# A change to a kernel

A Trainium2 kernel in raw Bass. Each change is traced through the code before it is run; then its result is given, and at the end why.

## The inputs

From the reference program:

~~~python
D_MODEL = 1024
BATCH = 1
SEQ = 2048
DEPTH = 1
MIX_WIDTH = D_MODEL
GLA_HEADS = 4
GLA_DV = (MIX_WIDTH // 2) // GLA_HEADS
GLA_DK = GLA_DV // 2
GLA_GATE_RANK = 16
GLA_GATE_NORM = 16.0
GLA_CHUNK = 16
RET_HEADS = 4
RET_DK = (MIX_WIDTH // 2) // RET_HEADS
RET_DV = RET_DK
RET_CHUNK = 128
ROPE_BASE = 10000.0
N_EXPERTS = 32
TOP_K = 4
D_EXPERT = D_MODEL
SWIGLU_LIMIT = 7.0
SWIGLU_ALPHA = 1.702
EPS = 1e-6
GLA_QK = GLA_HEADS * GLA_DK
GLA_VW = GLA_HEADS * GLA_DV
RET_QK = RET_HEADS * RET_DK
RET_VW = RET_HEADS * RET_DV
MIX_IN = 2 * GLA_QK + 2 * GLA_VW + GLA_GATE_RANK + 2 * RET_QK + 2 * RET_VW
kernel_name = 'hymba_gla_retnet_moe_adaln'
_drawn_inputs = setup_inputs
def setup_inputs(seed: int = 0) -> dict:
    key = jax.random.key(seed)
    ks = jax.random.split(key, 24)
    f32 = jnp.float32
    L, D, E, F = DEPTH, D_MODEL, N_EXPERTS, D_EXPERT
    nrm = lambda k, shape, fan: jax.random.normal(k, shape, f32) * (fan ** -0.5)
    x = jax.random.normal(ks[0], (BATCH, SEQ, D), f32)
    c = jax.random.normal(ks[1], (BATCH, D), f32)
    positions = (jnp.arange(SEQ, dtype=jnp.int32)[None, :]
                 + jax.random.randint(ks[2], (BATCH, 1), 0, 1024, dtype=jnp.int32))
    return {
        'x': x,
        'c': c,
        'positions': positions,
        'w_ada': nrm(ks[3], (L, D, 6 * D), D),
        'b_ada': 0.02 * jax.random.normal(ks[4], (L, 6 * D), f32),
        'norm1': 1.0 + 0.05 * jax.random.normal(ks[5], (L, D), f32),
        'w_in': nrm(ks[6], (L, D, MIX_IN), D),
        'w_gk2': nrm(ks[7], (L, GLA_GATE_RANK, GLA_QK), GLA_GATE_RANK),
        'b_gk': 0.1 * jax.random.normal(ks[8], (L, GLA_QK), f32),
        'gla_onorm': 1.0 + 0.05 * jax.random.normal(ks[9], (L, GLA_DV), f32),
        'ret_onorm': 1.0 + 0.05 * jax.random.normal(ks[10], (L, RET_DV), f32),
        'w_out': nrm(ks[11], (L, MIX_WIDTH, D), MIX_WIDTH),
        'norm2': 1.0 + 0.05 * jax.random.normal(ks[12], (L, D), f32),
        'w_router': nrm(ks[13], (L, D, E), D),
        'b_router': 0.01 * jax.random.normal(ks[14], (L, E), f32),
        'w_gu': nrm(ks[15], (L, E, D, 2 * F), D),
        'b_gu': 0.02 * jax.random.normal(ks[16], (L, E, 2 * F), f32),
        'w_down': nrm(ks[17], (L, E, F, D), F),
        'b_down': 0.02 * jax.random.normal(ks[18], (L, E, D), f32),
        'norm_f': 1.0 + 0.05 * jax.random.normal(ks[19], (D,), f32),
    }
def setup_inputs(seed=0):
    import zlib
    import numpy as np
    out = dict(_drawn_inputs(seed))
    spreads = {}
    factors = {'b_router': 2.673, 'b_gu': 6.905, 'b_down': 8.0}
    for name, (base, spread) in spreads.items():
        noise = np.random.default_rng([zlib.crc32(name.encode()), seed]).standard_normal(out[name].shape)
        drawn = base * np.exp(spread * noise) if base else spread * noise
        out[name] = __import__('jax').numpy.asarray(drawn.astype(out[name].dtype))
    for name, factor in factors.items():
        out[name] = (out[name] * factor).astype(out[name].dtype)
    return out
~~~

## The kernel

This version passes the check below. Parts that the changes do not touch are left out, as marked.

~~~python
from contextlib import ExitStack
import numpy as np
import concourse.bass as bass
from concourse import mybir
P = 128
F32 = mybir.dt.float32
F32R = mybir.dt.float32r
I32 = mybir.dt.int32
ALU = mybir.AluOpType
ACT = mybir.ActivationFunctionType
AX_X = mybir.AxisListType.X
D = 1024
S = 2048
NT = S // P
KD = D // P
# ... lines 16 to 18 left out
RH, RDK = 4, 128
# ... lines 20 to 29 left out
GT = 3
HALF, HR = GT, P // 2
SLOTS = GT + 1
# ... lines 33 to 35 left out
NG = (S * TOPK - E) // (GT * P) + E
# ... lines 37 to 262 left out
def projection_programs(nc, k, A, keep):
# ... lines 264 to 289 left out
    HALF = RDK // 2
# ... lines 291 to 476 left out
    def vector(dve):
# ... lines 478 to 505 left out
        def angles(n):
# ... lines 507 to 509 left out
            if n == 1:
                dve.wait_ge(pos_turned, 1)
                angle(nc.vector.tensor_copy(pos[:], mod_ps[:, 0:NT]))
                angle(nc.vector.tensor_tensor(red[:], pos[:].unsqueeze(2).to_broadcast([P, NT, HALF]),
                                              inv_freq[:].unsqueeze(1).to_broadcast([P, NT, HALF]), ALU.mult))
# ... lines 515 to 1122 left out
def routing_programs(nc, k, A, keep):
# ... lines 1124 to 1284 left out
    def vector(dve):
# ... lines 1286 to 1416 left out
        fin(nc.vector.tensor_scalar(col[:, 5:6], col[:, 5:6], float(GT), None, ALU.mult))
        fin(nc.vector.tensor_tensor(col[:, 6:7], of_full, col[:, 5:6], ALU.subtract))
        fin(nc.vector.tensor_scalar(table[:, 1:2], col[:, 6:7], float(GT), 0.0, ALU.min, ALU.max))
# ... lines 1420 to 1422 left out
        fin(nc.vector.scalar_tensor_tensor(out=table[:, 1:2], in0=col[:, 6:7], scalar=GT + 1.0, in1=table[:, 1:2],
# ... lines 1424 to 1486 left out
            nc.tensor.matmul(sm[:, E:2 * E], const("before"), mask[:], start=True, stop=True)
# ... lines 1488 to 1514 left out
        nc.tensor.matmul(sm[:, 0:E], turnedT[:, 2], const("before")[0:E, 0:E], start=True, stop=True)
        nc.tensor.matmul(sm[:, E:2 * E], turnedT[:, 1], const("before")[0:E, 0:E], start=True, stop=True)
# ... lines 1517 to 1523 left out
def expert_programs(nc, k, A, keep):
    const = keep["const"]
    NCH, NGU = 6, 4
    raw = pieces_of(keep["raw"])
    whi, wlo = ([keep["first"][:, part], keep["split"][:, part]] for part in range(2))
    ahi, alo = k.sb("a_hi", [P, SLOTS, KD, P], F32R), k.sb("a_lo", [P, GT, KD, P], F32R)
# ... lines 1530 to 1537 left out
    rec = k.sb("rec", [P, PLACES + GT, 2], I32)
# ... lines 1539 to 1557 left out
    def weighted_at(c, t):
        if t == HALF:
            return half_gu[:] if c == NGU + 1 else act_row[0:HR, HALF]
        return gu[:, 1] if c == NGU + 1 and t == 0 else act_row[:, t]
# ... lines 1562 to 1575 left out
    def place_in(w, after=0):
        return ((w >> 14) + after).with_bounds(min_val=0, max_val=PLACES - 1)
    class Group:
        def __init__(self, eng, g):
            self.word = load_word(eng, g)
            self.T, self.H = full_tiles(self.word), half_tiles(self.word)
            self.nT, self.nH = full_tiles(self.word, 3), half_tiles(self.word, 3)
            self.U = self.T + self.H
            self.half_at = self.T * self.H
            self.before = (self.word >> 6) & 255
            self.g = g
        def has(self, t):
            return self.H > 0 if t == HALF else self.T > t
        def chunk_tile(self, c, t):
            if t == HALF:
# ... lines 1591 to 1594 left out
        def pair_tile(self, q, t):
            if t == HALF:
                return self.before * 2 + self.U * (q + 1) + 1
            return self.before * 2 + self.U * q + (t + 2)
        def turn(self, t):
            return self.before + (self.T if t == HALF else t)
# ... lines 1601 to 1604 left out
    def sync(sp):
# ... lines 1606 to 1620 left out
        with sp.Fori(0, NG) as g:
            with sp.If(count > g):
# ... lines 1623 to 1630 left out
                with sp.If(G.nT > 0):
# ... lines 1632 to 1637 left out
    def gpsimd(pool):
# ... lines 1639 to 1646 left out
        nc.gpsimd.tensor_copy(next_token[:, 0:GT], rec[:, 0:GT, 0]).then_inc(next_set, 1)
# ... lines 1648 to 1652 left out
        nc.gpsimd.memset(xs[HR:P, HALF], 0.0).then_inc(pad_set, 1)
        nc.gpsimd.memset(act_row[HR:P, HALF], 0.0).then_inc(pad_set, 1)
# ... lines 1655 to 1657 left out
        for t in range(1, GT):
            with pool.If(first > t):
# ... lines 1660 to 1664 left out
        nc.gpsimd.tensor_copy(next_token[:, HALF:SLOTS], rec[:, bass.ds(place, 1), 0]).then_inc(next_set, 1)
        pool.wait_ge(next_set, 2)
        pool.sem_inc(wait_carrier, 1)
        with pool.If(half_tiles(first_word) > 0):
            pool.wait_ge(rows_in, full_tiles(first_word) * 16)
            pool.sem_inc(wait_carrier, 1)
            fetch_tile(HALF, HR)
# ... lines 1672 to 1674 left out
        with pool.Fori(0, NG) as g:
            with pool.If(count > g):
                G = Group(pool, g)
                next_word = load_word(pool, g + 1)
                with pool.If(G.nT > 0):
# ... lines 1680 to 1682 left out
                    nc.gpsimd.tensor_copy(next_token[:, 0:GT], rec[:, bass.ds(place, GT), 0]).then_inc(next_set, 1)
                    place = place_in(next_word, G.nT)
                    nc.gpsimd.tensor_copy(next_token[:, HALF:SLOTS], rec[:, bass.ds(place, 1), 0]).then_inc(next_set, 1)
                    pool.wait_ge(next_set, g * 2 + 4)
                    pool.sem_inc(wait_carrier, 1)
                    for t in range(GT):
                        with pool.If(G.nT > t):
                            fetch_tile(t)
                    with pool.If(G.nH > 0):
                        pool.wait_ge(rows_in, (G.before + G.U + G.nT) * 16)
                        pool.sem_inc(wait_carrier, 1)
                        fetch_tile(HALF, HR)
# ... lines 1695 to 1698 left out
                nc.gpsimd.tensor_copy(token[:, 0:GT], rec[:, bass.ds(place, GT), 0]).then_inc(token_set, 1)
                nc.gpsimd.tensor_copy(share[:, 0:GT], rec[:].bitcast(F32)[:, bass.ds(place, GT), 1]).then_inc(share_set, 1)
                place = place_in(G.word, G.T)
                nc.gpsimd.tensor_copy(token[:, HALF:SLOTS], rec[:, bass.ds(place, 1), 0]).then_inc(token_set, 1)
                nc.gpsimd.tensor_copy(share[:, HALF:SLOTS], rec[:].bitcast(F32)[:, bass.ds(place, 1), 1]).then_inc(share_set, 1)
                pool.wait_ge(token_set, g * 2 + 2)
                pool.sem_inc(wait_carrier, 1)
                for c in (NGU, NGU + 1):
                    for t in range(SLOTS):
                        with pool.If(G.has(t)):
                            rows = HR if t == HALF else P
                            pool.wait_ge(read_done, G.chunk_tile(c, t))
                            pool.sem_inc(wait_carrier, 1)
                            pool.indirect_dma_start(
                                out=keep["y"][c - NGU],
                                out_offset=bass.IndirectOffsetOnAxis(ap=token[0:rows, t:t + 1], axis=0),
                                in_=weighted_at(c, t), in_offset=None, compute_op=ALU.add).then_inc(y_out[c - NGU], 16)
    def scalar(act):
        act.wait_ge(rows_left, LEFT)
        listed = keep["places"].rearrange("(p q) c -> p q c", p=P)
        act.dma_start(rec[:, 0:GT], listed[:, 0:GT]).then_inc(rec_in, 16)
# ... lines 1720 to 1728 left out
        def rows_hi(turn, t):
            act.wait_ge(tx_done, turn + 2)
            n = HR if t == HALF else P
# ... lines 1732 to 1736 left out
        act.dma_start(rec[:, GT:PLACES], listed[:, GT:PLACES]).then_inc(rest_in, 16)
# ... lines 1738 to 1740 left out
        with act.Fori(0, NG) as g:
            with act.If(count > g):
                G = Group(act, g)
                nT = G.nT
                def activations_hi(q, t):
                    act.wait_ge(ta_done, G.pair_tile(q, t))
                    n = HR if t == HALF else P
                    nc.scalar.copy(ahi[:, t, 4 * q:4 * q + 4, 0:n], ta[:, :, 0:n]).then_inc(ahi_done, 1)
                def gate(q, t):
                    act.wait_ge(read_done, G.chunk_tile(2 * q, t))
                    out, gate_in = (act_row[0:HR, t], half_gu[:]) if t == HALF else (act_row[:, t], gu[:, t % 2])
                    nc.scalar.activation(out, gate_in, ACT.Silu, scale=SIG).then_inc(sg_done, 1)
                def own_rows_hi(t):
                    with act.If(G.T > t):
                        rows_hi(G.turn(t), t)
                def own_half_hi(after):
                    with act.If(G.half_at == after):
                        rows_hi(G.turn(HALF), HALF)
                for n in range(PIECES, 2 * PIECES + PIECES // 2):
                    if n % 2 == 0 and n // 2 - 1 <= GT:
                        t = n // 2 - 1
                        if t < GT:
# ... lines 1763 to 1765 left out
                for t in range(SLOTS):
                    with act.If(G.has(t)):
# ... lines 1768 to 1772 left out
                for t in range(SLOTS):
                    with act.If(G.has(t)):
# ... lines 1775 to 1777 left out
                for t in range(SLOTS):
                    with act.If(G.has(t)):
# ... lines 1780 to 1783 left out
                with act.If(nT > 0):
                    rows_hi(G.before + G.U, 0)
                for n in range(5 * PIECES + PIECES // 2, 6 * PIECES):
                    weights_hi(g, n, G.chunks_before(NGU))
                for t in range(1, SLOTS):
                    with act.If(G.has(t)):
                        activations_hi(1, t)
                for half in range(2):
                    with act.If(nT > 0):
                        for n in range(half * PIECES // 2, (half + 1) * PIECES // 2):
                            weights_hi(g + 1, n, G.chunks_before(NGU + 1))
                act.nop()
    def vector(dve):
# ... lines 1797 to 1816 left out
        def rows_lo(turn, t):
            n = HR if t == HALF else P
            for b in range(2):
                dve.wait_ge(xhi_done, turn * 2 + (b + 1))
                at = slice(4 * b, 4 * b + 4)
                out = xhi[:, t, at, HR:P] if t == HALF else xlo[:, t, at]
                nc.vector.tensor_tensor(out, tx[:, b, :, 0:n], xhi[:, t, at, 0:n], ALU.subtract).then_inc(xlo_done, 1)
        def join(G, c):
            dve.wait_ge(mm_done, G.chunk_tile(c, HALF))
            lo = acc[HR:P, bank(c, HALF)]
            if c < NGU:
# ... lines 1828 to 1831 left out
            dve.wait_ge(half_step, G.halves * 8 + (c + 1 if c < NGU else 2 * c - 3))
        def gate_bias(G, g, q, t):
            c = 2 * q
            if t == HALF:
# ... lines 1836 to 1838 left out
                else:
                    dve.wait_ge(act_done, G.pair_tile(0, HALF))
# ... lines 1841 to 1854 left out
            nc.vector.tensor_tensor(gu[:, t % 2], acc[:, bank(c, t)], bias[:, column(c):column(c) + N],
                                    ALU.add).then_inc(read_done, 1)
        def up_times_gate(G, q, t):
            c, u = 2 * q + 1, t % 2
            if t == HALF:
                dve.wait_ge(sg_done, G.pair_tile(q, t) - 1)
                join(G, c)
                nc.vector.scalar_tensor_tensor(out=half_gu[:], in0=acc[0:HR, bank(c, t)], scalar=1.0, in1=half_lo[:],
                                               op0=ALU.add, op1=ALU.add).then_inc(read_done, 1)
                dve.wait_ge(read_done, G.chunk_tile(c, t))
                nc.vector.tensor_scalar(half_gu[:], half_gu[:], LIMIT + 1.0, 1.0 - LIMIT, ALU.min, ALU.max
                                        ).then_inc(clip_step, 1)
                dve.wait_ge(clip_step, G.pair_tile(q, t) - 1)
                nc.vector.scalar_tensor_tensor(out=act_row[0:HR, t], in0=act_row[0:HR, t], scalar=float(MOST_GATE),
                                               in1=half_gu[:], op0=ALU.min, op1=ALU.mult).then_inc(act_done, 1)
                return
            dve.wait_ge(mm_done, G.chunk_tile(c, t))
            if t < 2:
                dve.wait_ge(sg_done, G.before * 2 + G.U * (q + 1))
            else:
                dve.wait_ge(act_done, G.pair_tile(q, t - 2))
            nc.vector.scalar_tensor_tensor(out=gu[:, u], in0=acc[:, bank(c, t)], scalar=1.0,
                                           in1=bias[:, column(c):column(c) + N], op0=ALU.add,
                                           op1=ALU.add).then_inc(read_done, 1)
            dve.wait_ge(read_done, G.chunk_tile(c, t))
            nc.vector.tensor_scalar(gu[:, u], gu[:, u], LIMIT + 1.0, 1.0 - LIMIT, ALU.min, ALU.max).then_inc(clip_step, 1)
            dve.wait_ge(clip_step, G.pair_tile(q, t) - 1)
            nc.vector.scalar_tensor_tensor(out=act_row[:, t], in0=act_row[:, t], scalar=float(MOST_GATE),
                                           in1=gu[:, u], op0=ALU.min, op1=ALU.mult).then_inc(act_done, 1)
        for b in range(2):
            dve.wait_ge(xhi_done, b + 1)
            nc.vector.tensor_tensor(xlo[:, 0, 4 * b:4 * b + 4], tx[:, b], xhi[:, 0, 4 * b:4 * b + 4],
                                    ALU.subtract).then_inc(xlo_done, 1)
        keep["first_weights_rest"]()
        dve.wait_ge(g2_in, 16)
        nc.vector.tensor_scalar(g2[:], g2[:], 1.0 / SIG, None, ALU.mult).then_inc(g2_set, 1)
        dve.wait_ge(g2_set, 1)
        count = field(dve, 0, COUNT, NG)
        with dve.Fori(0, NG) as g:
            with dve.If(count > g):
                G = Group(dve, g)
                G.halves = field(dve, g, HALVES, E)
                nT = G.nT
                def activations_lo(q, t):
                    s = slice(4 * q, 4 * q + 4)
                    dve.wait_ge(ahi_done, G.pair_tile(q, t) - 1)
                    out, n = (ahi[:, t, s, HR:P], HR) if t == HALF else (alo[:, t, s], P)
                    nc.vector.tensor_tensor(out, ta[:, :, 0:n], ahi[:, t, s, 0:n], ALU.subtract).then_inc(alo_done, 1)
                def weigh(c, t):
                    cols = slice((c - NGU) * N, (c - NGU + 1) * N)
                    if t == HALF:
                        join(G, c)
                        nc.vector.tensor_tensor(half_lo[:], acc[0:HR, bank(c, t)], half_lo[:], ALU.add).then_inc(half_step, 1)
                        dve.wait_ge(half_step, G.halves * 8 + 2 * (c - 1))
                        nc.vector.scalar_tensor_tensor(out=weighted_at(c, t), in0=half_lo[:], scalar=share[0:HR, t:t + 1],
                                                       in1=g2[0:HR, cols], op0=ALU.mult, op1=ALU.mult).then_inc(read_done, 1)
                        return
                    dve.wait_ge(mm_done, G.chunk_tile(c, t))
                    if c == NGU and t == 0:
                        dve.wait_ge(share_set, G.g * 2 + 2)
                    if c == NGU + 1 and t == 0:
                        dve.wait_ge(y_out[1], G.landed(0))
                    if c == NGU + 1 and t == 1:
                        dve.wait_ge(y_out[0], G.landed(G.U))
                    nc.vector.scalar_tensor_tensor(
                        out=weighted_at(c, t), in0=acc[:, bank(c, t)],
                        scalar=share[:, t:t + 1],
                        in1=g2[:, cols], op0=ALU.mult, op1=ALU.mult).then_inc(read_done, 1)
                def own_rows_lo(t):
                    with dve.If(G.T > t):
                        rows_lo(G.turn(t), t)
                def own_half_lo(after):
                    with dve.If(G.half_at == after):
                        rows_lo(G.turn(HALF), HALF)
                for c in range(NGU):
                    for n in range(PIECES):
                        if c == 0 and n % 2 == 0:
                            own_rows_lo(n // 2 + 1)
                            own_half_lo(n // 2 + 1)
                        weights_lo(g, PIECES * (c + 1) + n)
# ... lines 1935 to 1940 stand in the diff
                            if c % 2 == 0:
# ... lines 1942 to 1948 stand in the diff
                    rows_lo(G.before + G.U, 0)
                for n in range(5 * PIECES + PIECES // 2, 6 * PIECES):
                    weights_lo(g, n)
                for t in range(1, GT):
                    with dve.If(G.T > t):
                        activations_lo(1, t)
                        weigh(NGU, t - 1)
                with dve.If(G.H > 0):
                    activations_lo(1, HALF)
                for t in range(GT):
                    with dve.If(G.T == t + 1):
                        weigh(NGU, t)
                with dve.If(G.H > 0):
                    weigh(NGU, HALF)
                with dve.If(nT > 0):
                    for n in range(PIECES):
                        weights_lo(g + 1, n)
                for t in range(SLOTS):
                    with dve.If(G.has(t)):
                        weigh(NGU + 1, t)
                dve.nop()
    def tensor(pe):
        ident = const("ident")
        def rows(t):
            for s in range(KD):
                mm = nc.tensor.transpose(tx[:, s // 4, s % 4], xs[:, t, s * P:(s + 1) * P], ident)
            mm.then_inc(tx_done, 1)
        def activations(G, q, t):
            pe.wait_ge(act_done, G.pair_tile(q, t))
            pe.wait_ge(alo_done, G.pair_tile(q, t) - 1)
            for s in range(4):
                mm = nc.tensor.transpose(ta[:, s], act_row[:, t, s * P:(s + 1) * P], ident)
            mm.then_inc(ta_done, 1)
        pe.sem_inc(xlo_done, 2)
        pe.wait_ge(rows_left, LEFT)
        pe.wait_ge(rows_in, 16)
        pe.wait_ge(xlo_done, 2)
        rows(0)
        pe.wait_ge(word_set, 1)
        pe.wait_ge(pad_set, 3)
        count = field(pe, 0, COUNT, NG)
        with pe.Fori(0, NG) as g:
            with pe.If(count > g):
                G = Group(pe, g)
                nT = G.nT
                def next_row():
                    with pe.If(nT > 0):
                        pe.wait_ge(rows_in, (G.before + G.U + G.nT) * 16)
                        pe.wait_ge(xlo_done, (G.before + G.U) * 2 + 2)
                        rows(0)
                def own_half(after):
                    with pe.If(G.half_at == after):
                        pe.wait_ge(rows_in, (G.before + G.U) * 16)
                        pe.wait_ge(xlo_done, G.turn(HALF) * 2 + 2)
                        rows(HALF)
                def own_rows(t):
                    with pe.If(G.T > t):
                        pe.wait_ge(rows_in, (G.before + G.T) * 16)
                        pe.wait_ge(xlo_done, G.turn(t) * 2 + 2)
                        rows(t)
                for c in range(NCH):
                    pe.wait_ge(lo_done, G.pieces(PIECES * c + 1))
                    for t in range(SLOTS):
                        with pe.If(G.has(t)):
                            if c == 0:
                                pe.wait_ge(xlo_done, G.turn(t) * 2 + 4)
                            if t > 0:
                                pe.wait_ge(read_done, G.chunk_tile(c - 1, t) if c else G.chunks_before(0))
                            elif c >= 2:
                                pe.wait_ge(read_done, G.chunk_tile(c - 2, 0))
                            a_hi, a_lo = (xhi, xlo) if c < NGU else (ahi, alo)
                            for s in range(KD):
                                if s and s % SK == 0:
                                    mm.then_inc(mm_piece[s // SK - 1], 1)
                                    if t == 0:
                                        pe.wait_ge(lo_done, G.pieces(PIECES * c + s // SK + 1))
                                if c == 2 and s == KD - 1:
                                    activations(G, 0, t)
                                if c == NGU - 1 and t == 1 and s == KD - 1:
                                    activations(G, 1, 0)
                                if c == NGU - 1 and t == HALF and s == KD - 1:
                                    with pe.If(G.T < 2):
                                        activations(G, 1, 0)
                                if c == NGU and t == 0:
                                    if s == 0:
                                        pe.wait_ge(alo_done, G.before * 2 + G.U + 1)
                                    if s == KD // 2:
                                        with pe.If(G.U < 2):
                                            activations(G, 1, t)
                                        next_row()
                                if c == NGU and s == KD // 2:
                                    pe.wait_ge(alo_done, G.pair_tile(1, t))
# ... lines 2041 to 2049 stand in the diff
                                    own_half(t + 1)
                                out, w_hi, w_lo = acc[:, bank(c, t)], whi[c % 2][:, s], wlo[c % 2][:, s]
                                if t == HALF:
                                    nc.tensor.matmul(out, a_hi[:, t, s], w_hi, start=(s == 0), stop=False)
                                    mm = nc.tensor.matmul(out, a_hi[:, t, s], w_lo, start=False, stop=(s == KD - 1))
                                else:
                                    mm = split_product(nc, out, a_hi[:, t, s], a_lo[:, t, s], w_hi, w_lo, s == 0,
                                                       s == KD - 1)
                            mm.then_inc(mm_done, 1)
                pe.wait_ge(read_done, G.chunk_tile(NGU, 0))
                pe.nop()
    keep["y_out"], keep["warm"], keep["finish_carrier"] = y_out, share[:, SLOTS:], wait_carrier
    keep["expert_homes"] = xs, bias, act_row, gu, g2
    keep["y_rows_added"] = lambda eng: field(eng, 0, TOTAL, NG * SLOTS)
    return sync, gpsimd, scalar, vector, tensor
def finish_programs(nc, k, A, keep):
    const, y_out, y_rows = keep["const"], keep["y_out"], keep["y_rows_added"]
    xs, bias, act_row, gu, g2 = keep["expert_homes"]
    homes = [keep["raw"][:, i // 4, 2 * (i % 4):2 * (i % 4) + 2].rearrange("p s n -> p (s n)") for i in range(8)]
    homes += [xs[:, t] for t in range(SLOTS)] + [bias[:, j * D:(j + 1) * D] for j in range(2)]
    homes += [act_row[:, 2 * j:2 * j + 2].rearrange("p s n -> p (s n)") for j in range(2)]
    y, nf, squares = homes, g2[:], gu[:, 0].bitcast(mybir.dt.bfloat16)
    ssq, rms, rinv = (gu[:, 1, j * NT:(j + 1) * NT] for j in range(3))
    nf_in, sq_done, rms_done, inv_done, done, out_done, warmed = k.sems(
        "nf_in sq_done rms_done inv_done done out_done warmed")
    y_in = [k.sem(f"y_in{i}") for i in range(NT)]
    y_t = [a.rearrange("(t p) n -> p t n", p=P) for a in keep["y"]]
    out_t = keep["out"].rearrange("o (t p) d -> p (o t) d", p=P)
    warm = keep["warm"]
    BEHIND = 4
    EARLY = 8 + SLOTS + 2
    def sync(sp):
        total = y_rows(sp)
        def load(half, i):
            sp.dma_start(y[i][:, half * N:(half + 1) * N], y_t[half][:, i]).then_inc(y_in[i], 16)
        sp.wait_ge(y_out[0], total * 16 + 16)
        sp.sem_inc(keep["finish_carrier"], 1)
        for i in range(EARLY):
            load(0, i)
        sp.wait_ge(y_out[1], total * 16 + 16)
        sp.sem_inc(keep["finish_carrier"], 1)
        for i in range(NT):
            if i >= EARLY:
                load(0, i)
            load(1, i)
            if i == 0:
                sp.dma_start(nf, A["norm_f"].partition_broadcast(P)).then_inc(nf_in, 16)
    def scalar(act):
        nc.scalar.activation(warm, const("eps"), ACT.Sqrt).then_inc(warmed, 1)
        act.wait_ge(warmed, 1)
        def store(i):
            act.wait_ge(done, i + 1)
            act.dma_start(out_t[:, i], y[i]).then_inc(out_done, 16)
        for i in range(NT):
            act.wait_ge(y_in[i], 32)
            nc.scalar.activation(squares, y[i], ACT.Square, accum_out=ssq[:, i:i + 1]).then_inc(sq_done, 1)
            act.wait_ge(sq_done, i + 1)
            nc.scalar.activation(rms[:, i:i + 1], ssq[:, i:i + 1], ACT.Sqrt, scale=1.0 / D,
                                 bias=const("eps")).then_inc(rms_done, 1)
            if i >= BEHIND:
                store(i - BEHIND)
        for i in range(NT - BEHIND, NT):
            store(i)
        act.wait_ge(out_done, NT * 16)
    def vector(dve):
        dve.wait_ge(nf_in, 16)
        for i in range(NT):
            dve.wait_ge(rms_done, i + 1)
            nc.vector.reciprocal(rinv[:, i:i + 1], rms[:, i:i + 1]).then_inc(inv_done, 1)
            dve.wait_ge(inv_done, i + 1)
            nc.vector.scalar_tensor_tensor(out=y[i], in0=y[i], scalar=rinv[:, i:i + 1], in1=nf,
                                           op0=ALU.mult, op1=ALU.mult).then_inc(done, 1)
    return sync, scalar, vector
def phase_tokens(nc, k, A, keep):
    keep["rows_left"], keep["table_step"] = k.sems("rows_left table_step")
    with ExitStack() as ctx:
        kr = Kit(nc, ctx, "rou")
        route = routing_programs(nc, kr, A, keep)
    k.signals += kr.signals
    expert = expert_programs(nc, k, A, keep)
# ... lines 2130 to 2210 left out
~~~

## The check

Each version is built for the chip and then run in the instruction-level simulator with its race detector on. The run must end, and the outputs must be finite and agree with the reference within bounds. A version can fail by a data race, a semaphore race, a deadlock, NaN or inf, wrong values, a read of memory that it has not written, or a refusal by the build. The simulator fills memory that was never written with NaN and refuses most reads of bytes that still belong to an earlier tile. The race detector takes semaphore waits and drains, with what follows from them, as order. Queue order serves between TensorE's matmuls and transposes, except in the row-tile case below; on another engine it does not order a compute instruction's write after an earlier compute instruction's read, whatever the distance. It also counts as data races, when nothing orders them, two engines on one PSUM bank and 32-partition quadrant, reads included; two matmuls from different row tiles of one tiling mode into one bank and quadrant; and two Pool instructions in which different Q7 cores both read or both write the same 16 partitions, the cores being counted from each operand's start partition. A wait on an engine's compute instruction covers its earlier compute instructions. Most reads of SBUF or PSUM bytes last written under another tensor's name are refused, padding included.

## Change 1, to the kernel above

~~~diff
--- before.py
+++ after.py
@@ -1935,6 +1935,9 @@
                     if c == 0:
                         own_half_lo(GT)
                     for t in range(SLOTS):
+                        if c == NGU - 1 and t == 1:
+                            with dve.If(G.half_at == 1):
+                                activations_lo(1, 0)
                         with dve.If(G.has(t)):
                             if c == 2:
                                 activations_lo(0, t)
@@ -1942,7 +1945,8 @@
                                 gate_bias(G, g, c // 2, t)
                             else:
                                 up_times_gate(G, c // 2, t)
-                activations_lo(1, 0)
+                with dve.If(G.T + G.half_at != 2):
+                    activations_lo(1, 0)
                 for n in range(5 * PIECES, 5 * PIECES + PIECES // 2):
                     weights_lo(g, n)
                 with dve.If(nT > 0):
@@ -2041,9 +2045,12 @@
                                     if t + 1 < GT:
                                         with pe.If(G.T > t + 1):
                                             activations(G, 1, t + 1)
-                                    if t < GT:
+                                    if 0 < t < GT:
                                         with pe.If(G.half_at == t + 1):
                                             activations(G, 1, HALF)
+                                if c == NGU and t == 0 and s == KD - 1:
+                                    with pe.If(G.half_at == 1):
+                                        activations(G, 1, HALF)
                                 if c == 0 and s == 1 and t < GT:
                                     if t + 1 < GT:
                                         own_rows(t + 1)
~~~

### Trace

1. Hunks in diff order.
 - DVE, tile loop at c = NGU-1 = 3, t = 1: adds `activations_lo(1, 0)` under `G.half_at == 1`. It touches PSUM `ta`, `ahi`, `alo` and the semaphores `ahi_done` and `alo_done`.
 - DVE, after the c loop: the formerly unconditional `activations_lo(1, 0)` now runs under `G.T + G.half_at != 2`.
 - PE, c = NGU: the printed call for `activations(G, 1, HALF)` now needs `0 < t < GT`. For t = 0 it moves to s = KD-1 = 7 under `half_at == 1`. It touches `ta`, `act_row` and `ta_done`.

2. Group shapes. `self.half_at = self.T * self.H`, so T=1,H=1 gives 1; T=2,H=1 gives 2; T=3,H=1 gives 3; any H=0 gives 0; T=0 gives 0.
 The new sum T + half_at is:
 - T=1,H=0: 1, runs
 - T=1,H=1: 2, skipped
 - T=2,H=0: 2, skipped
 - T=2,H=1: 4, runs
 - T=3,H=0: 3, runs
 - T=3,H=1: 6, runs
 - T=0,H=1: 0, runs
 The added early call needs half_at = 1, which only T=1,H=1 satisfies. Question: does T=2,H=0 get `activations_lo(1, 0)` anywhere? The later DVE loop is `for t in range(1, GT)`, which covers only t = 1 and 2, and HALF has its own line. No printed DVE call covers tile 0 for T=2,H=0.

3. Early call for T=1,H=1, before=b, U=2. At c=3, t=1, DVE waits `ahi_done >= pair_tile(1,0)-1 = 2b+3`. That needs `ta` from PE. PE issues `activations(G, 1, 0)` at t == HALF, s == KD-1 under `G.T < 2`, before that tile's `mm_done`. It needs `act_done` of (1,0), which DVE's t=0 `up_times_gate` gives beforehand. DVE's later HALF work waits for `mm_done`, which PE reaches without needing `alo_done` of (1,0). The ACT order around it is partly left out. Nothing printed forms a cycle.

4. The moved PE call for T=1,H=1. At c=4, t=0, s=4, PE waits `alo_done >= pair_tile(1,0)`, and at s=7 it transposes HALF. `activations` waits `act_done` for (1,HALF) and `alo_done >= pair_tile(1,HALF)-1 = 2b+4`, where pair_tile(1,HALF) = 2b+5. With the initial one that the first `alo_done >= 1` wait demands, q=0 gives 2b+3 and (1,0) gives 2b+4, so this is met. The buffer `ta` is free by then. For t=1 and 2 the old call stays, so T=2,H=1 and T=3,H=1 still have their HALF turn. This part closes.

5. T=2,H=0 followed to the end, with b=0, U=2. The `alo_done` baseline is 1, and q=0 tiles 0 and 1 bring it to 3. At c=3, t=1, s=7 PE issues `activations(G, 1, 0)`, which waits for act and for `alo_done >= 3`, so it passes. ACT copies the high part. DVE skips the subtraction, so `alo_done` stays 3.
 PE at c=4, t=0, s=0 waits `G.before * 2 + G.U + 1` = 3 and passes. At s=4 it issues `next_row()` and then waits `pe.wait_ge(alo_done, G.pair_tile(1, t))` = 0 + 2 + 2 = 4. It stands at 3.

6. Can a later DVE instruction supply the missing increment? DVE next runs the weights and possibly `rows_lo`, then `activations_lo(1, 1)`. That waits `ahi_done >= pair_tile(1,1)-1 = 4`. The fourth high copy needs `ta_done` from PE's transpose of (1,1). The exact condition above that call is left out, but the call itself waits `alo_done >= pair_tile(1,1)-1 = 4`, so it cannot run while the count is 3. DVE waits for ACT, ACT for PE, and PE for DVE. Neither schedule nor timing can release this.

7. Does T=2,H=0 occur? There are S*TOPK = 8192 assignments over 32 experts, a mean of 256 rows. An expert with 193 to 256 rows has two full tiles and no half, if the half takes a remainder of up to 64 rows. Larger experts are split into groups of at most GT = 3 tiles, and their last group can also be 2 and 0. The table lines are partly left out, but across 32 experts the shape is practically sure to arise.

8. Weighing. The HALF move and the early call for T=1,H=1 stand. The skip condition conflates T=1,H=1 with T=2,H=0 and drops one `alo_done` increment, while PE's wait for 4 in step 5 stays. A stop comes before any wrong `alo` is consumed, since PE blocks ahead of that read. The forecast is a deadlock in the first group with two full tiles and no half.

Verdict before the run: it deadlocks (chance of passing: 3 in 100).

### Result

The version deadlocked.

~~~text
DeadlockException: Deadlock detected!
simulate(): machine quiescent with 7 timeline(s) still parked — deadlock:
  Core 0: DVE waits for ACT, ACT waits for PE, PE waits for DVE.
  The program has branches, so an instruction said to be still to come may never run.
  Core 0: DVE is stuck at I-10586 (TensorTensor, kernel.py:1902): tok_ahi_done (Sem162) is 17 and must be >= 18. ACT I-8702 (TensorCopy, kernel.py:1748) adds 1 on each pass of its loop, and ACT is stuck in that loop at I-8835; 7 more instructions would add to it.
  Core 0: ACT is stuck at I-8835 (TensorCopy, kernel.py:1748): tok_ta_done (Sem161) is 18 and must be >= 19. PE I-12125 (Matmult, kernel.py:1984) adds 1 on each pass of its loop, and PE is stuck in that loop at I-12579; 11 more instructions would add to it.
  Core 0: PE is stuck at I-12579 (CompareAndBranch, just before kernel.py:1984): tok_alo_done (Sem163) is 17 and must be >= 18. DVE I-10218 (TensorTensor, kernel.py:1902) adds 1 on each pass of its loop, and DVE is stuck in that loop at I-10586; 8 more instructions would add to it.
  Core 0: SP is stuck at I-13155 (FusedRegOps, just before kernel.py:1627): tok_lo_done (Sem156) is 128 and must be >= 129. DVE I-9879 (TensorTensor, kernel.py:1815) adds 1 on each pass of its loop, and DVE is stuck in that loop at I-10586; 23 more instructions would add to it.
  ... the rest is left out
~~~

## Trying a fix

Steps 5 and 6 found this. PE's missing `tok_alo_done` 18, DVE's `tok_ahi_done` 18 and ACT's `tok_ta_done` 19 fit `before` = 7, T=2, H=0: `pair_tile(1, 0)` = 18, `pair_tile(1, 1)` = 19. The skip must hold exactly where the early call ran, `half_at == 1`.

~~~diff
--- before.py
+++ after.py
@@ -1946,5 +1946,5 @@
                             else:
                                 up_times_gate(G, c // 2, t)
-                with dve.If(G.T + G.half_at != 2):
+                with dve.If(G.half_at != 1):
                     activations_lo(1, 0)
                 for n in range(5 * PIECES, 5 * PIECES + PIECES // 2):
~~~

The two DVE conditions become complements, so every group adds one `alo_done` for tile (1, 0), including T=2, H=0. PE then passes 18. The risk is T=1, H=1, kept as changed: its early subtraction needs ACT's copy before the HALF activation is complete, and ACT's order there is partly left out. PE's printed waits and the later HALF transpose give matching counts, so a second fault is unlikely. Chance of passing: 88 in 100.

The patched version passed the check.

The pass confirms that the skip condition was the fault. With the early subtraction and the later HALF turn kept for T=1, H=1, the version ends with correct values and no race in the simulator; no message shows whether the run had a group of that shape. The patched version was not run on a chip. The patch cures the fault, gives up nothing of the change and adds no order. The forecast's caution about ACT's order rested on left-out lines; no run tested either moved call alone.

## Why change 1 failed

Before the change, the unconditional `activations_lo(1, 0)` gave every group its increment. The deciding rule comes from the code: a wait that no reachable increment can meet never ends, so the guards of the early call and of the later call must be exact complements. A chip would hang too (not run): the Trainium skill's page on debugging hangs lists unsatisfiable semaphore waits as a cause of hangs.

The trace in hindsight. The forecast was right. Step 2 decided it by tabulating the sum for each shape, and steps 5 and 6 followed the missing increment into the three-engine cycle. The baseline of 1 for `alo_done`, inferred from the waits, is borne out: 14 + 1 + 2 = 17. One remark in step 6 is false, without effect on the forecast: the condition above the call for (1, 1) is not left out. It is `if c == NGU and s == KD // 2:`, printed directly above the wait and the diff's lines, so the call follows the wait of step 5.

Step 7 rested on a guess about the left-out table lines; the result bears out that the shape occurs. Step 3 noted that part of the ACT order is left out. The pass of the patched version agrees with steps 3 and 4 on the early call and the moved HALF turn, in the simulator, as far as the run had groups with T=1, H=1.

To carry over. When a semaphore-counted call that every group needs is moved under a condition for some group shapes, tabulate both guards over every (T, H) pair and check that exactly one runs in each. A sum such as `G.T + G.half_at` can give the same value for two shapes.
